# A change to a kernel

A Trainium2 kernel in raw Bass. Each change is traced through the code before it is run; then its result is given, and at the end why.

## The inputs

From the reference program:

~~~python
D_MODEL = 1024
BATCH = 1
SEQ = 512
DEPTH = 1
SB_HEADS = 8
SB_HEAD_DIM = 64
SB_WIDTH = SB_HEADS * SB_HEAD_DIM
SB_BLOCK = 128
GDN_HEADS = 4
GDN_HEAD_DIM = 128
GDN_WIDTH = GDN_HEADS * GDN_HEAD_DIM
GDN_CONV = 4
GDN_CHUNK = 64
D_MIX = SB_WIDTH + GDN_WIDTH
D_IN = 3 * SB_WIDTH + 4 * GDN_WIDTH + 2 * GDN_HEADS
PEER_HEADS = 8
PEER_NKEYS = 128
PEER_EXPERTS = PEER_NKEYS * PEER_NKEYS
PEER_DKEY = 256
PEER_HALF = PEER_DKEY // 2
PEER_TOPK = 16
PEER_TOKEN_BLOCK = 128
EPS = 1e-6
kernel_name = 'hybrid_stickbreak_gdn_peer'
_drawn_inputs = setup_inputs
def setup_inputs(seed: int = 0) -> dict:
    key = jax.random.key(seed)
    ks = jax.random.split(key, 17)
    f32 = jnp.float32
    L = DEPTH
    def nrm(k, shape, scale):
        return jax.random.normal(k, shape, f32) * scale
    def gain(k, shape):
        return 1.0 + 0.02 * jax.random.normal(k, shape, f32)
    dt = jnp.exp(jax.random.uniform(ks[8], (L, GDN_HEADS), f32, math.log(1e-3), math.log(1e-1)))
    return {
        'x': jax.random.normal(ks[0], (BATCH, SEQ, D_MODEL), f32),
        'norm1_g': gain(ks[1], (L, D_MODEL)),
        'w_in': nrm(ks[2], (L, D_MODEL, D_IN), D_MODEL ** -0.5),
        'sb_q_norm_g': gain(ks[3], (L, SB_HEAD_DIM)),
        'sb_k_norm_g': gain(ks[4], (L, SB_HEAD_DIM)),
        'sb_out_norm_g': gain(ks[5], (L, SB_HEAD_DIM)),
        'gdn_conv_w': nrm(ks[6], (L, GDN_CONV, 3 * GDN_WIDTH), GDN_CONV ** -0.5),
        'gdn_a_log': jnp.log(jax.random.uniform(ks[7], (L, GDN_HEADS), f32, 1.0, 16.0)),
        'gdn_dt_bias': dt + jnp.log(-jnp.expm1(-dt)),
        'gdn_out_norm_g': gain(ks[9], (L, GDN_HEAD_DIM)),
        'w_out': nrm(ks[10], (L, D_MIX, D_MODEL), D_MIX ** -0.5),
        'norm2_g': gain(ks[11], (L, D_MODEL)),
        'peer_w_q': nrm(ks[12], (L, D_MODEL, PEER_HEADS * PEER_DKEY), D_MODEL ** -0.5),
        'peer_keys1': nrm(ks[13], (L, PEER_HEADS, PEER_NKEYS, PEER_HALF), PEER_HALF ** -0.5),
        'peer_keys2': nrm(ks[14], (L, PEER_HEADS, PEER_NKEYS, PEER_HALF), PEER_HALF ** -0.5),
        'peer_u': nrm(ks[15], (L, PEER_EXPERTS, D_MODEL), D_MODEL ** -0.5),
        'peer_v': nrm(ks[16], (L, PEER_EXPERTS, D_MODEL), PEER_TOPK ** -0.5),
    }
def setup_inputs(seed=0):
    import zlib
    import numpy as np
    out = dict(_drawn_inputs(seed))
    spreads = {}
    factors = {'sb_q_norm_g': 5.552,
     'sb_k_norm_g': 6.448,
     'sb_out_norm_g': 3.399,
     'gdn_out_norm_g': 15.256,
     'norm2_g': 13.034}
    for name, (base, spread) in spreads.items():
        noise = np.random.default_rng([zlib.crc32(name.encode()), seed]).standard_normal(out[name].shape)
        drawn = base * np.exp(spread * noise) if base else spread * noise
        out[name] = __import__('jax').numpy.asarray(drawn.astype(out[name].dtype))
    for name, factor in factors.items():
        out[name] = (out[name] * factor).astype(out[name].dtype)
    return out
~~~

## The kernel

This version passes the check below. Parts that the changes do not touch are left out, as marked.

~~~python
import math
from contextlib import ExitStack
import concourse.bass as bass
from concourse import mybir
ALU = mybir.AluOpType
ACT = mybir.ActivationFunctionType
AX = mybir.AxisListType
F32 = mybir.dt.float32
I32 = mybir.dt.int32
U32 = mybir.dt.uint32
P = 128
D = 1024
T = 512
NT = T // P
DC = D // P
SBH, SBD = 8, 64
SBW = SBH * SBD
GH, GD = 4, 128
GW = GH * GD
CONV = 4
EPS = 1e-6
COL_GQ, COL_Z = 3 * SBW, 3 * SBW + 3 * GW
COL_AB = COL_Z + GW
PH, NKEYS, HALF, TOPK = 8, 128, 128, 16
KEY_BITS = 7
NS = 2 * PH
SEL = PH * TOPK
# ... lines 28 to 31 left out
GT = 2
NG = NT // GT
TG = GT * P
# ... lines 35 to 41 stand in the diff
WRING = [3, 2]
AT_ONCE = [4, 2, 1, 1]
# ... lines 44 to 46 left out
UH = 2
UK = UH * TOPK
NQ = P // UK
# ... lines 50 to 52 left out
CHOOSE_AT, CHOOSE_EVERY = SEL - 20, 14
LINKS = 13
def link_places():
# ... lines 56 to 67 stand in the diff
SOFT_BEFORE = 8
WEIGH_BEFORE, WEIGH_AFTER = [UK - 4, UK - 3, UK - 2], [1, 2, 3]
SOFT = {UK * (k + 1) - SOFT_BEFORE: k for k in range(UNITS)}
def spread(main, extra):
    out, j = [], 0
    for i, m in enumerate(main):
        out.append(m)
        want = len(extra) * (i + 1) // len(main)
        out += extra[j:want]
        j = want
    return out
# ... lines 79 to 81 left out
def unit_of(g, name, part, k):
    return 4 * BLOCKS[g].index(name) + 2 * part + k
def inverse(t):
    return [("bc", t, 0), ("kk", t, 0)] + [(kind, t, lv) for lv in range(NL) for kind in ("x", "y")]
# ... lines 86 to 91 left out
        for kind, behind in (("z", 0), ("r", ahead), ("o", ahead + 1), ("sp", 1)):
# ... lines 93 to 99 left out
def first_group():
    after = {0: [("ga", 0, 0)], 1: [("silu", 0, 0), ("ga", 0, 1)], 4: [("silu", 0, 3), ("sqr", 0, 0)],
# ... lines 102 to 130 stand in the diff
             11: [("sback", 2, 0), ("sback", 3, 0)]}
    for u in range(12):
        out.append(("proj", 1, u))
# ... lines 134 to 164 left out
    at = {}
# ... lines 166 to 182 left out
def banks_of(step, turn):
    kind, t, i = step
# ... lines 185 to 187 left out
    if kind in ("kk", "x", "mk", "nw", "os") or kind == "mix" and t < GT:
        return [a]
    if kind in ("qk", "y", "mv", "vn", "st"):
        return [b]
# ... lines 192 to 198 stand in the diff
        return [(a, b)[i if kind == "h2T" else "qs".index(kind)]]
    if kind in ("h2T", "q", "s"):
# ... lines 201 to 206 stand in the diff
def layer_kernel(nc, x, norm1_g, w_in, w_ab, sb_q_norm_g, sb_k_norm_g, sb_out_norm_g, gdn_conv_w, gdn_a_log,
                 gdn_dt_bias, gdn_out_norm_g, w_out, norm2_g, peer_w_q, keys_t, peer_u, peer_v, out):
# ... lines 209 to 211 left out
    w_q_d = peer_w_q[0].rearrange("(c p) n -> p c n", p=P)
# ... lines 213 to 225 left out
    with ExitStack() as ctx:
        def sb(name, shape, dt=F32):
# ... lines 228 to 230 left out
        arena = sb("arena", [P, 211 * KB])
        def at(kb, *shape):
            n = math.prod(shape)
            o = int(kb * KB)
            v = arena[:, o:o + n]
            if len(shape) == 2:
                v = v.rearrange("p (a b) -> p a b", a=shape[0])
            elif len(shape) == 3:
                v = v.rearrange("p (a b c) -> p a b c", a=shape[0], b=shape[1])
            return v
        xs = at(0, NT, D)
        S = at(189, GH, P)
        lv_mask = at(191, NL, P)
        sv = [at(194.5, GT, SBW), at(166, GT, SBW)]
# ... lines 245 to 247 left out
        wab = at(187.5, DC, 2 * GH)
        halo = at(187.75, 3 * GH, CONV - 1)
        rs_k, rq, rq2, brs, lnrs = (at(188 + 0.0625 * i, NT, GH) for i in range(5))
        xsc, xss = at(188.375, NT), at(188.5625, NT)
        ea, nea = at(188.4375, GH), at(188.5, GH)
        hT = [at(16, DC, TG), at(138, DC, TG)]
        wbuf = [[at(24 + 8 * i, DC, WCOLS) for i in range(3)], [at(146 + 8 * i, DC, WCOLS) for i in range(2)]]
        junk = [[at(16, D), at(20, D)], [at(170, D), at(174, D)]]
        diag = [at(126, GT, P), at(178, GT, P)]
        raw = [[at(138, TG + CONV - 1), at(139.03125, TG + CONV - 1)], [at(134, TG + CONV - 1), at(135.03125, TG + CONV - 1)]]
# ... lines 258 to 270 left out
        og = [at(182, GT, GW), at(134, GT, GW)]
# ... lines 272 to 279 left out
        mixT = [at(k, DC, P) for k in (203, 207, 118, 118)]
        h2 = at(102, D)
        w_out_s = [[at(48 + 4 * c, D) for c in range(DC)], [at(k, D) for k in (194.5, 198.5, 178, 110, 114, 162, 166, 170)]]
        w_q_h = [[at(k + 4 * c, NS * HALF // 2) for c in range(DC)] for k in (16, 138)]
        w_q_s = [at(138 + 8 * c, NS * HALF) for c in range(DC)]
        keysT = at(130, NS, NKEYS)
        UB, VB = 8, 10
# ... lines 287 to 295 stand in the diff
        dots, gel, wt = (at(91 + 0.5 * i, SEL) for i in range(3))
        eidT = [at(92.5 + 0.125 * i, UK).bitcast(U32) for i in range(2 * PH // UH)]
        wT = at(93.5, UK)
# ... lines 299 to 307 left out
        g2b = at(106, D)
        qs = [at(110, NS, P), at(122, NS, P)]
        h2T = [at(k, DC, P) for k in (118, 182, 118, 118)]
# ... lines 311 to 320 left out
        cwc = sb("cwc", [P, 3 * GH, CONV])
# ... lines 322 to 327 stand in the diff
        psum = ctx.enter_context(nc.psum_tensor("psum", [P, 8, 512], F32))
        bank = [psum[:, i] for i in range(8)]
        h2p = psum[:, 4:6].rearrange("p a b -> p (a b)")
        u_in = [sem(f"u_in{i}") for i in range(UB)]
        v_in = [sem(f"v_in{i}") for i in range(VB)]
        first_in = [sem(f"first_in{i}") for i in range(FIRST)]
        tail_in = [sem(f"tail_in{i}") for i in range(UB)]
        w_block_in = [[sem(f"w{g}{i}_in") for i in range(WRING[g])] for g in range(NG)]
        x_in = [sem(f"x{t}_in") for t in range(NT)]
# ... lines 337 to 344 stand in the diff
            "linked", "weighed", "gel_rdy", "z_clear", "y_half", "y_out", "last_out", "stored")}
        def filled(kind, t, i=0, slot=0):
            b, n = USE[kind, t, i, slot]
            return bank_full[b], n
        def read(kind, t, i=0, slot=0):
            b, n = USE[kind, t, i, slot]
            return bank_read[b], n
        def bank_for(kind, t, i=0, slot=0):
            return bank[USE[kind, t, i, slot][0]]
        def heads(v):
            return v.rearrange("p (h i) -> p h i", h=GH)
# ... lines 356 to 359 left out
        def linked(t, h, link):
            return s["linked"], CHOICES.index((t, h)) * LINKS + link + 1
        def of(g):
            return slice(g * GT, (g + 1) * GT)
# ... lines 364 to 377 stand in the diff
            return group, place, group * (UK // NQ) + place
        pars = [(cwc[:], gdn_conv_w),
                (abc[:, 0:GH], gdn_a_log[0].partition_broadcast(P)),
# ... lines 381 to 387 left out
        def _(sp):
            def w_block(g, b):
                block_ = BLOCK_COL[BLOCKS[g][b // 2]] // WCOLS + b % 2
                slot = b % WRING[g]
                if b >= WRING[g]:
                    sp.wait_ge(*filled("proj", g, 2 * (b - WRING[g]) + 1))
                sp.dma_start(wbuf[g][slot], w_in[block_]).then_inc(w_block_in[g][slot], 16)
            for t in range(GT):
                sp.dma_start(xs[:, t], x_d[:, t]).then_inc(x_in[t], 16)
            w_block(0, 0)
            sp.dma_start(g1c[:], norm1_g).then_inc(s["g1_in"], 16)
            sp.dma_start(wab, w_ab).then_inc(s["wab_in"], 16)
            for dst, src in pars:
                sp.dma_start(dst, src).then_inc(s["par_in"], 16)
            for b in range(1, NBLK):
# ... lines 403 to 408 stand in the diff
            sp.wait_ge(*filled("y", 1, NL - 1))
            for t in range(GT):
# ... lines 411 to 424 stand in the diff
            sp.wait_ge(*filled("ss", 1, 1))
            sp.dma_start(w_out_s[1][2], w_out_d[:, 2]).then_inc(s["wout_in"], 16)
            for t in range(GT, NT):
                sp.wait_ge(*filled("y", t, NL - 1))
                sp.wait_ge(*read("qk", t))
            for c in (3, 4):
                sp.dma_start(w_out_s[1][c], w_out_d[:, c]).then_inc(s["wout_in"], 16)
            sp.wait_ge(*filled("mk", 3))
# ... lines 433 to 443 left out
            sp.dma_start(keysT, keys_t[0].rearrange("a d n -> d a n")).then_inc(s["keys_in"], 16)
            sp.wait_ge(*filled("wo", 3, 1))
            for c in (3, 4, 5, 7):
                sp.dma_start(w_q_s[c], w_q_d[:, c]).then_inc(s["wq_in"], 16)
            for i in range(NT):
                for half in range(2 if i < NT - 1 else 1):
                    cols = slice(half * 512, (half + 1) * 512)
                    sp.wait_ge(s["y_out"], 2 * i + half + 1)
                    for q in range(NQ):
                        sp.dma_start(out_d[q * UK:(q + 1) * UK, i, cols], xs[q::NQ, i, cols]).then_inc(s["stored"], 16)
# ... lines 454 to 459 stand in the diff
                return pool.affine_select(out=dst, in_=src, compare_op=op, fill=fill, base=base,
                                          pattern=[[step, P]], channel_multiplier=cm)
            tri(ident[:], ones[:], ALU.is_equal, 0, 1, -1, 0.0).then_inc(s["ident_rdy"], 1)
# ... lines 463 to 492 left out
            pool.engine_nop().then_inc(s["consts"], 1)
            def gather_u(i, c):
# ... lines 495 to 507 stand in the diff
                    pool.wait_ge(s["wo_part"], n - FIRST + 1)
                elif n == FIRST + UB - 1:
                    pool.wait_ge(*filled("wo", 1, 1))
                if n >= FIRST + UB:
                    pool.wait_ge(s["u_free"], n - UB + 1)
# ... lines 513 to 515 left out
            def gather_v(k, j):
# ... lines 517 to 523 left out
                if TAIL <= n < TAIL + UB:
                    pool.wait_ge(s["u_free"], NT * SEL - UB + n - TAIL + 1)
                pool.indirect_dma_start(row, None, v_d,
                                        bass.IndirectOffsetOnAxis(ap=eidT[k % (2 * PH // UH)][:, at_:at_ + 1], axis=0)
                                        ).then_inc(landed, 16)
# ... lines 529 to 535 stand in the diff
                    pool.wait_ge(*filled("q", 1, 1))
                if EARLY_AT <= n < EARLY_AT + EARLY:
                    gather_v(*divmod(n - EARLY_AT, UK))
# ... lines 539 to 541 left out
        def _(pe):
# ... lines 543 to 547 left out
            def project(g, u):
                name, part, k = unit(g, u)
# ... lines 550 to 623 left out
            def delta(kind, t, i):
                g = t // GT
                tile_ = slice(t % GT * P, (t % GT + 1) * P)
                cols = [slice(h * P, (h + 1) * P) for h in range(GH)]
# ... lines 628 to 715 left out
            def step_(kind, t, i):
# ... lines 717 to 753 left out
                elif kind == "wo" and t == 1:
                    if i == 0:
                        both = [claim("wo", 1, half) for half in range(2)]
                        for a in range(2):
                            pe.wait_ge(*read("mix", 1, a))
                        for c in range(DC):
# ... lines 760 to 764 left out
                            if c < DC - 1:
                                mm.then_inc(s["wo_part"], 1)
                        mm.then_inc(filled("wo", 1, 1)[0], 1)
                elif kind == "wo":
                    ps = claim("wo", t, i)
                    for a in range(2):
                        pe.wait_ge(*read("mix", t, a))
                    if i == 0:
                        pe.wait_ge(s["wout_in"], 16 * DC * (t // GT + 1))
                    for c in range(DC):
                        mm = pe.matmul(ps, mixT[t][:, c], w_out_s[t // GT][c][:, i * 512:(i + 1) * 512], start=c == 0, stop=c == DC - 1)
# ... lines 776 to 782 stand in the diff
                elif kind == "q":
                    ps = claim("q", t, i)
# ... lines 785 to 795 stand in the diff
                    mm.then_inc(filled("q", t, i)[0], 1)
                elif kind == "s":
# ... lines 798 to 804 stand in the diff
                    delta(kind, t, i)
            def load_y(i):
# ... lines 807 to 811 left out
                for half in range(2):
                    pe.wait_ge(*read("wo", i, half))
# ... lines 814 to 850 left out
        def _(act):
# ... lines 852 to 862 left out
                    act.activation(gt2[:, tiles], gt2[:, tiles], ACT.Ln, bias=1.0).then_inc(s["gate_act"], 1)
# ... lines 864 to 872 left out
                    act.activation(lnrs[:, tiles], rs_k[:, tiles], ACT.Ln).then_inc(s["gate_act"], 1)
            def projected(g, u):
                name, part, k = unit(g, u)
# ... lines 876 to 884 left out
                else:
                    dst = sv[g] if name == "sv" else stage[name][g]
                    ins = act.copy(dst[:, k, part * WCOLS:(part + 1) * WCOLS], ps)
                ins.then_inc(read("proj", g, u)[0], 1)
            def silu(g, u):
                name, part, k = unit(g, u)
                n = UNITS_DONE.index(("proj", g, u))
                act.wait_ge(s["conv_done"], n + 1)
                dst = {"gk": gkT, "gq": gqT, "gv": gvT}[name][g][:, 2 * part + k]
                act.activation(dst, conv[g][n % 2], ACT.Silu).then_inc(s["silu_done"], 1)
            def attention(kind, t, i):
                n, g = STICKS.index((t, i)), t // GT
# ... lines 897 to 903 stand in the diff
                        act.wait_ge(s["r_ps"], n - 1)
# ... lines 905 to 910 left out
                    act.activation(e, e, ACT.Ln, bias=1.0).then_inc(s["l_rdy"], 1)
# ... lines 912 to 916 left out
                else:
                    hs, n = step_heads(t, i), AT_ONCE[t]
                    act.wait_ge(*filled("o", t, i))
                    act.copy(osb[g][:, t % GT].rearrange("p (h d) -> p h d", d=SBD)[:, hs[0]:hs[-1] + 1:2],
                             bank_for("o", t, i)[:, 0:n * SBD].rearrange("p (h d) -> p h d", d=SBD)).then_inc(read("o", t, i)[0], 1)
            def step_(kind, t, i):
                g = t // GT
                if kind == "xsq":
                    if t:
# ... lines 926 to 936 stand in the diff
                    act.wait_ge(*filled("ht", t, i))
                    act.activation(hT[t][:, i], bank_for("ht", t, i)[:, 0:TG], ACT.Copy, scale=g1c[:, i:i + 1]).then_inc(read("ht", t, i)[0], 1)
                elif kind == "proj":
# ... lines 940 to 959 left out
                elif kind == "sback":
                    act.wait_ge(*filled("sback", t, i))
                    act.activation((skT if i else sqT)[g][:, :, t % GT * P:(t % GT + 1) * P], heads(bank_for("sback", t, i)), ACT.Copy,
                                   scale=sgc[:, i:i + 1]).then_inc(read("sback", t, i)[0], 1)
# ... lines 964 to 992 left out
                elif kind == "os":
                    act.wait_ge(*filled("os", t))
# ... lines 995 to 997 left out
                    act.copy(og[g][:, t % GT], bank_for("os", t)).then_inc(read("os", t)[0], 1)
                elif kind == "osn":
                    act.drain()
                    act.activation(osb_sq[t], osb[g] if t >= GT else osb[g][:, t], ACT.Square).then_inc(s["osq_rdy"], 1)
                elif kind == "mix":
# ... lines 1003 to 1008 stand in the diff
                elif kind == "h2T":
                    act.wait_ge(*filled("h2T", t, i))
                    if t == 1 and i == 0:
                        act.wait_ge(s["u_free"], FIRST)
                    elif t and i == 0:
                        act.wait_ge(*filled("q", t - 1, 3))
                    act.copy(h2T[t][:, 4 * i:4 * i + 4], heads(bank_for("h2T", t, i))).then_inc(read("h2T", t, i)[0], 1)
                elif kind == "q":
                    act.wait_ge(*filled("q", t, i))
# ... lines 1018 to 1028 stand in the diff
                v = gates[k * UK // SEL % 2][:, k * UK % SEL:k * UK % SEL + UK]
                act.wait_ge(*linked(k * UH // PH, k * UH % PH + UH - 1, 7))
                act.activation(v, v, ACT.Exp).then_inc(s["e_out"], 1)
            def finish(i):
                for half in range(2):
                    if half:
                        act.wait_ge(s["v_free"], SEL * (i + 1))
                    else:
# ... lines 1037 to 1043 stand in the diff
                    for b in (4, 5):
                        act.wait_ge(bank_read[b], BEFORE_USES[b])
                for half in range(2):
                    ins = act.copy(bank[4 + half], h2[:, half * 512:(half + 1) * 512])
                ins.then_inc(s["h2p_rdy"], 1)
            def gelu(k):
                c = slice(k % (SEL // UK) * UK, (k % (SEL // UK) + 1) * UK)
                act.wait_ge(s["u_free"], (k + 1) * UK)
# ... lines 1052 to 1073 left out
        def _(dve):
            def rsqrt(dst, v, n, add):
                t = st[:, 2, 0:dst.shape[-1]]
                w = st[:, 1, 0:dst.shape[-1]]
                dve.tensor_scalar(w, v, n, add, ALU.mult, ALU.add)
                dve.drain()
                dve.tensor_scalar(dst.bitcast(I32), w.bitcast(I32), 1, None, ALU.arith_shift_right)
                dve.drain()
                dve.tensor_scalar(dst.bitcast(I32), dst.bitcast(I32), -1.0, float(0x5F3759DF), ALU.mult, ALU.add)
                dve.drain()
                for _ in range(3):
                    dve.tensor_tensor(t, dst, dst, ALU.mult)
                    dve.drain()
                    dve.scalar_tensor_tensor(t, t, -0.5, w, ALU.mult, ALU.mult)
# ... lines 1088 to 1101 stand in the diff
                    for i in range(2):
                        dve.wait_ge(*filled("mix", 1, i))
                for k in range(GT):
                    ins = dve.tensor_scalar(diag[g][:, k], ident[:], xsc[:, n + k:n + k + 1], None, ALU.mult)
                ins.then_inc(s["diag_rdy"], 1)
            def conv_unit(g, u):
                name, part, k = unit(g, u)
# ... lines 1109 to 1136 left out
                    dve.scalar_tensor_tensor(gt2[:, tiles], gt1[:, tiles], -1.0, gt1[:, tiles], ALU.mult, ALU.min).then_inc(s["gate_dve"], 1)
# ... lines 1138 to 1159 left out
            def lengths(g, i):
# ... lines 1161 to 1165 left out
                dst = (rq if i else rs_k)[:, of(g)].rearrange("p t h -> p (t h)")
# ... lines 1167 to 1173 left out
            def norm_heads(v, sq, extra):
                if len(v.shape) == 3:
                    v, sq = (a.rearrange("p t (h d) -> p (t h) d", d=SBD) for a in (v, sq))
                else:
                    v, sq = (a.rearrange("p (h d) -> p h d", d=SBD) for a in (v, sq))
                n = v.shape[1]
                ss, rs = st[:, 3, 0:n], st[:, 0, 0:n]
# ... lines 1181 to 1196 left out
            def delta(kind, t, i):
# ... lines 1198 to 1203 left out
                    dve.tensor_tensor(decT[t], heads(bank_for("bc", t)), causal_add[:].unsqueeze(1).to_broadcast([P, GH, P]), ALU.add
                                      ).then_inc(read("bc", t)[0], 1)
                    dve.wait_ge(s["silu_done"], 12 * g + 4)
                    dve.wait_ge(*filled("bc", t, 0, 1))
                    dve.tensor_tensor(kbT[t], gkT[g][:, :, tile_], heads(bank_for("bc", t, 0, 1)), ALU.mult
                                      ).then_inc(read("bc", t, 0, 1)[0], 1)
# ... lines 1210 to 1212 left out
                    dve.tensor_tensor(AT_[t], heads(bank_for("kk", t)), decT[t], ALU.mult).then_inc(read("kk", t)[0], 1)
# ... lines 1214 to 1217 left out
                    dve.tensor_tensor(attnT[t], heads(bank_for("qk", t)), decT[t], ALU.mult).then_inc(read("qk", t)[0], 1)
# ... lines 1219 to 1249 left out
                elif kind == "st":
# ... lines 1251 to 1254 left out
                    dve.tensor_tensor(S, S, heads(bank_for("st", t)), ALU.add).then_inc(read("st", t)[0], 1)
                    dve.drain()
                    dve.engine_nop().then_inc(s["s_rdy"], 1)
                elif kind == "on":
                    both = t < GT
                    n = GH + SBH if both else GH
# ... lines 1261 to 1268 stand in the diff
                    if both:
                        dve.wait_ge(s["osq_rdy"], t + 1)
                        dve.tensor_reduce(st[:, 3, GH:n], osb_sq[t].rearrange("p (h d) -> p h d", h=SBH), AX.X, ALU.add)
# ... lines 1272 to 1274 left out
                    if both:
                        v = osb[g][:, t % GT].rearrange("p (h d) -> p h d", h=SBH)
# ... lines 1277 to 1282 stand in the diff
                        ins = dve.scalar_tensor_tensor(og[g][:, t % GT, c], og[g][:, t % GT, c], rs[:, h:h + 1], ztok[g][:, t % GT, c],
                                                       ALU.mult, ALU.mult)
                    ins.then_inc(s["on_rdy"], 1)
            def norm2(t):
                xt = xs[:, t]
                if t >= 1:
                    dve.wait_ge(s["h2p_rdy"], t)
# ... lines 1290 to 1300 stand in the diff
                    scale_x(t)
                elif kind == "proj" and unit(t, i)[0] in CHANNELS:
# ... lines 1303 to 1307 left out
                elif kind == "sn":
                    dve.wait_ge(s["sq_rdy"], NORMED.index(("sn", t, i)) + 1)
                    v, sq = stage["sk" if i else "sq"][g], squares[g]
                    if g == 0:
                        v, sq = v[:, t], sq[:, t]
                    norm_heads(v, sq, 1.0 if i else SBD ** -0.5).then_inc(s["snorm"], 1)
# ... lines 1314 to 1317 left out
                    norm_heads(osb[g] if t >= GT else osb[g][:, t], osb_sq[t], 1.0).then_inc(s["osn_rdy"], 1)
                elif kind == "add":
# ... lines 1320 to 1338 stand in the diff
                    for a in range(2):
# ... lines 1340 to 1421 left out
                dve.tensor_tensor_reduce(row, row, h2p, 1.0, 0.0, ALU.mult, ALU.add, dots[:, c:c + 1]).then_inc(s["u_free"], 1)
# ... lines 1423 to 1438 left out
def kernel(**inputs):
# ... lines 1440 to 1453 left out
    for name in ("x", "norm1_g", "w_in", "w_ab", "sb_q_norm_g", "sb_k_norm_g", "sb_out_norm_g", "gdn_conv_w", "gdn_a_log",
# ... lines 1455 to 1457 left out
        args.append(nc.dram_tensor(f"in_{name}", v.shape, _mybir.dt.from_np(v.dtype), kind="ExternalInput").ap())
# ... lines 1459 to 1462 left out
~~~

## The check

Each version is built for the chip and then run in the instruction-level simulator with its race detector on. The run must end, and the outputs must be finite and agree with the reference within bounds. A version can fail by a data race, a semaphore race, a deadlock, NaN or inf, wrong values, a read of memory that it has not written, or a refusal by the build. The simulator fills memory that was never written with NaN and refuses most reads of bytes that still belong to an earlier tile.

## Change 1, to the kernel above

~~~diff
--- before.py
+++ after.py
@@ -35,7 +35,7 @@
 BLOCK_COL = {"gq": COL_GQ, "gk": COL_GQ + GW, "gv": COL_GQ + 2 * GW, "z": COL_Z,
              "sq": 0, "sk": SBW, "sv": 2 * SBW}
 CHANNELS = ("gq", "gk", "gv")
-BLOCKS = [["gk", "gq", "gv", "z", "sk", "sq", "sv"], ["sk", "sq", "sv", "gk", "gq", "gv", "z"]]
+BLOCKS = [["gk", "gq", "gv", "sk", "sq", "sv", "z"], ["sk", "sq", "sv", "gk", "gq", "gv", "z"]]
 WCOLS = 256
 NBLK = 2 * len(BLOCKS[0])
 NUNIT = 2 * NBLK
@@ -56,12 +56,12 @@
     at = {}
     first = {(i, h): (i - 1) * SEL + CHOOSE_AT + CHOOSE_EVERY * h for i in range(1, NT) for h in range(PH)}
     first.update({(0, h): 24 + CHOOSE_EVERY * (h - 3) for h in range(3, PH)})
-    first[0, 2] = 9
+    first[0, 2] = 11
     for choice, n in first.items():
         for link in range(LINKS):
             at.setdefault(n + link, []).append(choice + (link,))
     for link in range(LINKS):
-        at.setdefault(1 + link // 2, []).append((0, 1, link))
+        at.setdefault(2 + link // 2, []).append((0, 1, link))
     return at
 LINK_AT = link_places()
 CHOICES = [(0, 0)] + sorted({choice[:2] for links in LINK_AT.values() for choice in links})
@@ -102,29 +102,31 @@
              5: [("ss", 0, 0), ("silu", 0, 4), ("ga", 0, 2)], 8: [("silu", 0, 7), ("sqr", 0, 1)],
              9: [("ss", 0, 1), ("silu", 0, 8)],
              10: [("silu", 0, 9), ("qk", 0, 0), ("qk", 1, 0)], 13: [("mv", 0, 0)], 14: [("mv", 1, 0), ("mk", 0, 0)],
-             15: [("mk", 1, 0)], 18: [("sn", 0, 1)], 19: [("sn", 1, 1)], 20: [("sback", 0, 1)],
-             21: [("sback", 1, 1)], 22: [("sn", 0, 0)], 23: [("sn", 1, 0)], 24: [("sback", 0, 0)], 25: [("sback", 1, 0)]}
-    head, late = [], []
+             15: [("mk", 1, 0), ("sn", 0, 1)], 16: [("sn", 1, 1)], 17: [("sback", 0, 1)], 18: [("sback", 1, 1), ("sn", 0, 0)],
+             19: [("sn", 1, 0)], 20: [("sback", 0, 0)], 21: [("sback", 1, 0), ("z", 0, 0), ("z", 0, 1)],
+             22: [("sp", 0, 0), ("r", 0, 0), ("sp", 0, 1), ("nw", 0, 0)], 23: [("r", 0, 1), ("vn", 0, 0), ("o", 0, 0)],
+             24: [("o", 0, 1), ("osn", 0, 0), ("os", 0, 0), ("st", 0, 0)], 25: [("on", 0, 0)],
+             26: [("mix", 0, 0), ("og", 0, 0)], 27: [("mix", 0, 1), ("nw", 1, 0)]}
+    first, second = inverse(0), inverse(1)
+    out = [("xsq", 0, 0), ("xsc", 0, 0)] + [("ht", 0, i) for i in range(DC)]
     for u in range(NUNIT):
-        at = head if u <= 5 else late
-        at.append(("proj", 0, u))
-        at += after[u] if u in after else [("silu", 0, u - 1)] if 1 <= u <= 12 else []
-    chains = []
-    for a, b in zip(inverse(0), inverse(1)):
-        chains += [a, b]
-    out = [("xsq", 0, 0), ("xsc", 0, 0)] + [("ht", 0, i) for i in range(DC)] + head + spread(late, chains)
-    out += [("z", 0, 0), ("z", 0, 1), ("nw", 0, 0), ("sp", 0, 0), ("r", 0, 0), ("vn", 0, 0), ("sp", 0, 1), ("r", 0, 1),
-            ("o", 0, 0), ("os", 0, 0), ("o", 0, 1), ("osn", 0, 0), ("on", 0, 0), ("nw", 1, 0), ("st", 0, 0),
-            ("z", 1, 0), ("z", 1, 1), ("sp", 1, 0), ("sp", 1, 1), ("mix", 0, 0), ("mix", 0, 1), ("r", 1, 0),
-            ("wo", 0, 0), ("add", 0, 0), ("wo", 0, 1), ("add", 0, 1), ("n2", 0, 0), ("vn", 1, 0), ("z", 1, 2),
-            ("os", 1, 0), ("st", 1, 0), ("h2T", 0, 0), ("h2T", 0, 1), ("r", 1, 1), ("sp", 1, 2), ("z", 1, 3), ("q", 0, 0),
-            ("sp", 1, 3), ("s", 0, 0), ("choose", 0, 0), ("o", 1, 0), ("o", 1, 1), ("r", 1, 2), ("o", 1, 2),
-            ("r", 1, 3), ("o", 1, 3), ("osn", 1, 0), ("on", 1, 0)]
-    out += [("q", 0, 1), ("s", 0, 1), ("mix", 1, 0), ("mix", 1, 1), ("wo", 1, 0), ("wo", 1, 1), ("add", 1, 0), ("add", 1, 1),
-            ("n2", 1, 0), ("xsq", 1, 0), ("q", 0, 2), ("s", 0, 2)]
-    return out + [("h2T", 1, 0), ("h2T", 1, 1), ("q", 1, 0), ("s", 1, 0), ("q", 1, 1), ("s", 1, 1)]
-HELD = {("st", 1, 0): 1, ("add", 1, 0): 8, ("add", 1, 1): 8, ("n2", 1, 0): 8}
+        out.append(("proj", 0, u))
+        out += after[u] if u in after else [("silu", 0, u - 1)] if 1 <= u <= 12 else []
+        out += first[u - 6:u - 5] if u >= 6 else []
+        out += second[u - 7:u - 6] if u >= 7 else []
+    out += [("wo", 0, 0), ("add", 0, 0), ("wo", 0, 1), ("add", 0, 1), ("n2", 0, 0), ("vn", 1, 0), ("z", 1, 0),
+            ("os", 1, 0), ("sp", 1, 0), ("z", 1, 1), ("h2T", 0, 0), ("h2T", 0, 1), ("st", 1, 0), ("sp", 1, 1), ("q", 0, 0),
+            ("r", 1, 0), ("s", 0, 0), ("choose", 0, 0), ("z", 1, 2), ("r", 1, 1), ("o", 1, 0), ("z", 1, 3), ("o", 1, 1),
+            ("sp", 1, 2), ("r", 1, 2), ("sp", 1, 3), ("o", 1, 2), ("r", 1, 3), ("o", 1, 3), ("osn", 1, 0), ("on", 1, 0), ("og", 1, 0),
+            ("q", 0, NQ), ("s", 0, NQ), ("mix", 1, 0), ("mix", 1, 1), ("wo", 1, 0), ("wo", 1, 1), ("add", 1, 0), ("add", 1, 1),
+            ("n2", 1, 0), ("q", 0, 1), ("s", 0, 1), ("xsq", 1, 0)]
+    return out + [("h2T", 1, 0), ("h2T", 1, 1), ("q", 1, 0), ("q", 1, 1), ("s", 1, 0), ("s", 1, 1), ("q", 0, 2), ("s", 0, 2)]
+HELD = {("st", 1, 0): 0, ("on", 1, 0): 0, ("og", 1, 0): 0, ("add", 1, 0): 8, ("add", 1, 1): 8, ("n2", 1, 0): 10}
 LAST_QUERIES = {26: ("q", 0, 3), 27: ("s", 0, 3), 28: ("q", 1, 2), 29: ("s", 1, 2), 30: ("q", 1, 3), 31: ("s", 1, 3)}
+def queries(t, i):
+    if t == 0 and i in (0, NQ):
+        return range(2 * (i // NQ), 2 * (i // NQ) + 2)
+    return range(4 * i, 4 * i + 4)
 def second_group():
     out = [("ht", 1, i) for i in range(DC)]
     norms = {5: [("sn", 2, 1)], 7: [("sback", 2, 1)], 8: [("sback", 3, 1)], 9: [("sn", 2, 0)],
@@ -192,7 +194,7 @@
     if kind == "z":
         return [(STICKS.index((t, i)) % 3) + (0 if t < GT else 1)]
     if kind == "o":
-        return [3 if t < GT else 0]
+        return [7 if t == 0 else 3 if t == 1 else 0]
     if kind == "wo" and t < GT:
         return [(a, b)[i]]
     if t == 0 and (kind == "h2T" or kind in ("q", "s") and i == 0):
@@ -201,6 +203,8 @@
         return [turn % 4]
     if kind in ("mix", "wo") or kind == "sback" and t >= GT:
         return [2 + turn % 2]
+    if t == 0 and kind == "proj" and i >= 22:
+        return [2 + i % 2]
     if kind in ("ht", "proj", "ss", "sback") or kind == "ga" and i != 1:
         return [turn % 4 if t == 0 or kind == "sback" else 2 + turn % 2]
     return []
@@ -287,9 +291,9 @@
         TAIL = NT * SEL - UK
         v_row = [at(16 + 4 * i if i < 8 else 203 + 4 * (i - 8), D) for i in range(VB)]
         u_row = [at(48 + 4 * i, D) for i in range(UB)]
-        FIRST = 8
-        first_row = [at(k, D) for k in (122, 126, 174, 80, 84, 170, 178, 182)]
-        EARLY, EARLY_AT = 8, 29
+        FIRST = 9
+        first_row = [at(k, D) for k in (203, 174, 80, 84, 122, 126, 170, 178, 182)]
+        EARLY, EARLY_AT = 10, 24
         zrows = [at(80, UK * ZG), at(84.5, UK * ZG)]
         eid = [at(89 + 0.5 * i, SEL).bitcast(U32) for i in range(2)]
         gates = [at(90 + 0.5 * i, SEL) for i in range(2)]
@@ -322,6 +326,7 @@
         abc = sb("abc", [P, 2 * GH])
         st = sb("st", [P, 4, 32])
         quarter = st[:, 3, 32 - NQ:]
+        eps, ss0, xss2, xroot = st[:, 0, 16:17], st[:, 0, 17:18], st[:, 0, 20:20 + NT], st[:, 0, 24:24 + NT]
         ab = sb("ab", [P, NT, 2 * GH])
         gt = sb("gt", [P, 10, NT, GH])
         g_, beta, ngc, egc, nbe, ekd, etot, gt1, gt2, gt3 = (gt[:, i] for i in range(10))
@@ -337,8 +342,8 @@
         bank_full = [sem(f"bank{b}_full") for b in range(8)]
         bank_read = [sem(f"bank{b}_read") for b in range(8)]
         s = {n: sem(n) for n in (
-            "ident_rdy", "consts", "g1_in", "par_in", "wab_in", "wout_in", "wo_part", "wq_in", "keys_in", "g2_in",
-            "xss_rdy", "diag_rdy", "conv_done", "silu_done", "gsq_rdy", "rs_rdy", "gate_dve", "gate_act",
+            "ident_rdy", "consts", "g1_in", "par_in", "wab_in", "wout_in", "wo_part", "wq_in", "wq_far_in", "keys_in", "g2_in",
+            "xss_rdy", "eps_rdy", "x0_rdy", "root_rdy", "ss0_rdy", "xss2_rdy", "root2_rdy", "diag_rdy", "conv_done", "silu_done", "gsq_rdy", "rs_rdy", "gate_dve", "gate_act",
             "sq_rdy", "snorm", "qd_rdy", "decT_add", "dec_rdy", "s_rdy", "on_rdy", "osq_rdy", "osn_rdy",
             "l_rdy", "sp_rdy", "r_ps",
             "h2_rdy", "h2p_rdy", "e_out", "u_free", "v_free",
@@ -364,14 +369,14 @@
         def u_place(n):
             if n < FIRST:
                 return first_row[n], first_in[n], 1
-            return u_row[n % UB], u_in[n % UB], (n - FIRST) // UB + 1
+            return u_row[(n - FIRST) % UB], u_in[(n - FIRST) % UB], (n - FIRST) // UB + 1
         def v_place(n):
             m = n - TAIL
             if m < 0:
                 return v_row[n % VB], v_in[n % VB], n // VB + 1, n - VB + 1
             s_, turn_ = m % (VB + UB), m // (VB + UB)
             if s_ < UB:
-                return u_row[s_], tail_in[s_], turn_ + 1, n - VB - UB + 1 if turn_ else 0
+                return u_row[(NT * SEL + s_ - FIRST) % UB], tail_in[s_], turn_ + 1, n - VB - UB + 1 if turn_ else 0
             return v_row[s_ - UB], v_in[s_ - UB], TAIL // VB + turn_ + 1, n - VB - UB + 1
         def unit_rows(j):
             group, place = j % NQ, j // NQ
@@ -403,6 +408,7 @@
                 w_block(0, b)
             for t in range(GT, NT):
                 sp.dma_start(xs[:, t], x_d[:, t]).then_inc(x_in[t], 16)
+            sp.dma_start(keysT, keys_t[0].rearrange("a d n -> d a n")).then_inc(s["keys_in"], 16)
             for c in range(5, DC):
                 sp.dma_start(w_out_s[0][c], w_out_d[:, c]).then_inc(s["wout_in"], 16)
             sp.wait_ge(*filled("y", 0, NL - 1))
@@ -411,14 +417,13 @@
                 sp.wait_ge(*read("qk", t))
             for c in range(5):
                 sp.dma_start(w_out_s[0][c], w_out_d[:, c]).then_inc(s["wout_in"], 16)
+            sp.wait_ge(*filled("os", 0))
+            sp.dma_start(g2b, norm2_g[0].partition_broadcast(P)).then_inc(s["g2_in"], 16)
             sp.wait_ge(*filled("proj", 0, NUNIT - 1))
             sp.wait_ge(*filled("sback", 1, 0))
             for half in range(2):
                 for c in range(DC):
-                    sp.dma_start(w_q_h[half][c], w_q_d[:, c, half * NS // 2 * HALF:(half + 1) * NS // 2 * HALF]).then_inc(s["wq_in"], 16)
-            sp.dma_start(keysT, keys_t[0].rearrange("a d n -> d a n")).then_inc(s["keys_in"], 16)
-            sp.wait_ge(*filled("os", 0))
-            sp.dma_start(g2b, norm2_g[0].partition_broadcast(P)).then_inc(s["g2_in"], 16)
+                    sp.dma_start(w_q_h[half][c], w_q_d[:, c, half * NS // 2 * HALF:(half + 1) * NS // 2 * HALF]).then_inc(s["wq_far_in" if half else "wq_in"], 16)
             sp.wait_ge(*filled("q", 1, 3))
             for b in range(NBLK):
                 w_block(1, b)
@@ -454,6 +459,7 @@
             sp.wait_ge(s["stored"], 16 * 2 * NQ * NT)
         @block.gpsimd
         def _(pool):
+            pool.memset(eps, EPS).then_inc(s["eps_rdy"], 1)
             pool.memset(ones[:], 1.0)
             pool.drain()
             def tri(dst, src, op, base, cm, step, fill):
@@ -495,13 +501,16 @@
                 n = i * SEL + c
                 if c % TOPK == 0:
                     pool.wait_ge(*linked(i, c // TOPK, 11))
-                if n == 0:
+                if n == 1:
+                    pool.wait_ge(*filled("z", 1, SBH // AT_ONCE[1] - 1))
+                elif n == 2:
+                    pool.wait_ge(*filled("os", 1))
+                    pool.wait_ge(*filled("st", 1))
+                elif n == 4:
                     pool.wait_ge(*filled("o", 1, SBH // AT_ONCE[1] - 1))
-                elif n == 3:
-                    pool.wait_ge(*filled("st", 1))
-                elif n == 5:
+                elif n == 6:
                     pool.wait_ge(s["on_rdy"], 2)
-                elif n == 6:
+                elif n == 7:
                     for half in range(2):
                         pool.wait_ge(*filled("mix", 1, half))
                 elif FIRST <= n < FIRST + UB - 1:
@@ -529,7 +538,7 @@
             for n in range(NT * SEL + LAG):
                 if n < NT * SEL:
                     gather_u(*divmod(n, SEL))
-                if n == UK // 2:
+                if n == FIRST + UB:
                     pool.memset(zrows[0], 0.0)
                     pool.memset(zrows[1], 0.0).then_inc(s["z_clear"], 1)
                 if n == EARLY_AT:
@@ -776,7 +785,7 @@
                     mm.then_inc(filled("wo", t, i)[0], 1)
                 elif kind == "h2T":
                     ps = claim("h2T", t, i)
-                    pe.wait_ge(s["h2_rdy"], t + 1)
+                    pe.wait_ge(s["h2_rdy"], 2 * t + i + 1)
                     for c in range(4):
                         mm = pe.transpose(ps[:, c * P:(c + 1) * P], h2[:, (4 * i + c) * P:(4 * i + c + 1) * P], ident[:])
                     mm.then_inc(filled("h2T", t, i)[0], 1)
@@ -785,11 +794,11 @@
                     if i == 0:
                         for a in range(2):
                             pe.wait_ge(*read("h2T", t, a))
-                    if i % 2 == 0:
-                        pe.wait_ge(s["wq_in"], 16 * DC * (3 if t >= GT else 1 + i // 2))
-                    for j in range(4 * i, 4 * i + 4):
+                    if i in (0, 2):
+                        pe.wait_ge(s["wq_far_in" if i and t < GT else "wq_in"], 16 * DC * (2 if t >= GT else 1))
+                    for j in queries(t, i):
                         for c in range(DC):
-                            w = w_q_s[c] if t >= GT else w_q_h[i // 2][c]
+                            w = w_q_s[c] if t >= GT else w_q_h[j // (NS // 2)][c]
                             at_ = j if t >= GT else j % (NS // 2)
                             mm = pe.matmul(ps[:, j % 4 * P:(j % 4 + 1) * P], w[:, at_ * HALF:(at_ + 1) * HALF], h2T[t][:, c],
                                            start=c == 0, stop=c == DC - 1)
@@ -798,7 +807,7 @@
                     ps = claim("s", t, i)
                     pe.wait_ge(*read("q", t, i))
                     pe.wait_ge(s["keys_in"], 16 * (t // GT + 1))
-                    for j in range(4 * i, 4 * i + 4):
+                    for j in queries(t, i):
                         mm = pe.matmul(ps[:, j % 4 * NKEYS:(j % 4 + 1) * NKEYS], qs[t % 2][:, j], keysT[:, j], start=True, stop=True)
                     mm.then_inc(filled("s", t, i)[0], 1)
                 elif kind in ("bc", "kk", "qk", "x", "y", "mk", "mv", "nw", "vn", "os", "st"):
@@ -897,7 +906,7 @@
                 width = (t + 1) * AT_ONCE[t] * P
                 if kind == "z":
                     e = ez[g][n % 2][:, 0:width]
-                    if n == 0:
+                    if n in (0, 2):
                         act.preload_act_table_set("natural_log_exp_and_others")
                     act.wait_ge(*filled("z", t, i))
                     if n >= 2 and g == 0:
@@ -926,11 +935,39 @@
                         for i in range(2):
                             act.wait_ge(*filled("mix", 1, i))
                         act.wait_ge(s["u_free"], FIRST)
+                    if t == 0:
+                        act.preload_act_table_set("natural_log_exp_and_others")
                     for k in range(0 if t else 1, GT):
                         n = GT * t + k
                         act.wait_ge(x_in[n], 16)
                         ins = act.activation(junk[t][k], xs[:, n], ACT.Square, accum_out=xss[:, n:n + 1])
                     ins.then_inc(s["xss_rdy"], 1)
+                elif kind == "xsc":
+                    v = slice(GT * t, GT * t + GT)
+                    if t == 0:
+                        act.wait_ge(s["eps_rdy"], 1)
+                        act.wait_ge(s["x0_rdy"], 1)
+                    act.drain()
+                    act.activation(xroot[:, v], xss[:, v], ACT.Ln, bias=eps, scale=1.0 / D)
+                    act.drain()
+                    act.activation(xroot[:, v], xroot[:, v], ACT.Exp, scale=-0.5).then_inc(s["root_rdy"], 1)
+                elif kind == "add":
+                    if t == 0:
+                        act.wait_ge(*read("wo", t, i))
+                        act.activation(h2[:, i * 512:(i + 1) * 512], xs[:, t, i * 512:(i + 1) * 512], ACT.Square,
+                                       accum_out=xss2[:, 0:1] if i else ss0).then_inc(s["xss2_rdy" if i else "ss0_rdy"], 1)
+                    elif i:
+                        for half in range(2):
+                            act.wait_ge(*read("wo", t, half))
+                        act.activation(mixT[t].rearrange("p c q -> p (c q)"), xs[:, t], ACT.Square, accum_out=xss2[:, t:t + 1]
+                                       ).then_inc(s["xss2_rdy"], 1)
+                elif kind == "n2":
+                    if t == 0:
+                        act.wait_ge(s["ss0_rdy"], 2)
+                    act.drain()
+                    act.activation(xroot[:, t:t + 1], xss2[:, t:t + 1], ACT.Ln, bias=eps if t else ss0, scale=1.0 / D)
+                    act.drain()
+                    act.activation(xroot[:, t:t + 1], xroot[:, t:t + 1], ACT.Exp, scale=-0.5).then_inc(s["root2_rdy"], 1)
                 elif kind == "ht":
                     if t == 0 and i == 0:
                         act.wait_ge(s["g1_in"], 16)
@@ -1003,6 +1040,7 @@
                     act.wait_ge(*filled("mix", t, i))
                     if t == 3 and i == 0:
                         act.wait_ge(*filled("wo", 2, 1))
+                        act.drain()
                     gain = ggc[:] if i else sgc[:, 2:3]
                     act.activation(mixT[t][:, 4 * i:4 * i + 4], heads(bank_for("mix", t, i)), ACT.Copy, scale=gain
                                    ).then_inc(read("mix", t, i)[0], 1)
@@ -1018,11 +1056,15 @@
                     if t >= 2:
                         act.wait_ge(*linked(t - 2, PH - 1, 3))
                     elif t == 1 and i == 0:
-                        act.wait_ge(s["u_free"], 2)
-                    act.copy(qs[t % 2][:, 4 * i:4 * i + 4], heads(bank_for("q", t, i))).then_inc(read("q", t, i)[0], 1)
+                        act.wait_ge(s["u_free"], 6)
+                    js = queries(t, i)
+                    act.copy(qs[t % 2][:, js[0]:js[-1] + 1], heads(bank_for("q", t, i))[:, js[0] % 4:js[-1] % 4 + 1]
+                             ).then_inc(read("q", t, i)[0], 1)
                 elif kind == "s":
                     act.wait_ge(*filled("s", t, i))
-                    act.copy(qs[t % 2][:, 4 * i:4 * i + 4], heads(bank_for("s", t, i))).then_inc(read("s", t, i)[0], 1)
+                    js = queries(t, i)
+                    act.copy(qs[t % 2][:, js[0]:js[-1] + 1], heads(bank_for("s", t, i))[:, js[0] % 4:js[-1] % 4 + 1]
+                             ).then_inc(read("s", t, i)[0], 1)
                     if t == 0 and i == 0:
                         load_h2(0)
             def soft(k):
@@ -1037,7 +1079,7 @@
                         act.wait_ge(s["y_half"], i + 1)
                     act.copy(xs[:, i, half * 512:(half + 1) * 512], bank[6 + half]).then_inc(s["y_out"], 1)
             def load_h2(i):
-                act.wait_ge(s["h2_rdy"], i + 1)
+                act.wait_ge(s["h2_rdy"], 2 * (i + 1))
                 if i:
                     act.wait_ge(s["u_free"], i * SEL)
                 else:
@@ -1088,14 +1130,27 @@
                     dve.drain()
                     dve.scalar_tensor_tensor(dst, t, 1.5, dst, ALU.add, ALU.mult)
                     dve.drain()
+            def polish(dst, seed, w):
+                t = st[:, 2, 0:dst.shape[-1]]
+                dve.scalar_tensor_tensor(t, seed, -0.5, w, ALU.mult, ALU.mult)
+                dve.drain()
+                dve.tensor_tensor(t, t, seed, ALU.mult)
+                dve.drain()
+                dve.scalar_tensor_tensor(dst, t, 1.5, seed, ALU.add, ALU.mult)
+                dve.drain()
             def scale_x(g):
                 n = GT * g
                 if g == 0:
                     dve.wait_ge(x_in[0], 16)
-                    dve.tensor_tensor_reduce(junk[0][0], xs[:, 0], xs[:, 0], 1.0, 0.0, ALU.mult, ALU.add, xss[:, 0:1])
+                    dve.tensor_tensor_reduce(junk[0][0], xs[:, 0], xs[:, 0], 1.0, 0.0, ALU.mult, ALU.add, xss[:, 0:1]
+                                             ).then_inc(s["x0_rdy"], 1)
                 dve.wait_ge(s["xss_rdy"], g + 1)
                 dve.drain()
-                rsqrt(xsc[:, n:n + GT], xss[:, n:n + GT], 1.0 / D, EPS)
+                w = st[:, 1, 0:GT]
+                dve.tensor_scalar(w, xss[:, n:n + GT], 1.0 / D, EPS, ALU.mult, ALU.add)
+                dve.drain()
+                dve.wait_ge(s["root_rdy"], g + 1)
+                polish(xsc[:, n:n + GT], xroot[:, n:n + GT], w)
                 if g == 0:
                     dve.wait_ge(s["ident_rdy"], 1)
                 else:
@@ -1261,8 +1316,6 @@
                     ss, rs = st[:, 3, 0:GH], st[:, 0, 0:GH]
                     dve.wait_ge(*read("os", t))
                     dve.wait_ge(s["rs_rdy"], 2 * g + 2)
-                    for u in range(unit_of(g, "z", 0, 0), unit_of(g, "z", 1, 1) + 1):
-                        dve.wait_ge(*read("proj", g, u))
                     dve.drain()
                     dve.tensor_reduce(ss, heads(og_sq[t]), AX.X, ALU.add)
                     dve.drain()
@@ -1277,6 +1330,12 @@
                         dve.tensor_tensor(v, v, st[:, 0, GH:n].unsqueeze(2).to_broadcast([P, SBH, SBD]), ALU.mult
                                           ).then_inc(s["osn_rdy"], 1)
                     dve.tensor_tensor(rs, rs, rq[:, t], ALU.mult)
+                    if not both:
+                        delta("og", t, 0)
+                elif kind == "og":
+                    rs = st[:, 0, 0:GH]
+                    for part in range(2):
+                        dve.wait_ge(*read("proj", g, unit_of(g, "z", part, t % GT)))
                     dve.drain()
                     for h in range(GH):
                         c = slice(h * GD, (h + 1) * GD)
@@ -1290,11 +1349,16 @@
                     dve.wait_ge(*filled("h2T", t - 1, 1))
                 if t == 0:
                     dve.wait_ge(s["g2_in"], 16)
+                dve.wait_ge(s["xss2_rdy"], t + 1)
+                w = st[:, 1, 0:1]
+                dve.scalar_tensor_tensor(w, xss2[:, t:t + 1], 1.0 / D, eps if t else ss0, ALU.mult, ALU.add)
                 dve.drain()
-                dve.tensor_tensor_reduce(h2, xt, xt, 1.0, 0.0, ALU.mult, ALU.add, st[:, 3, 0:1])
-                dve.drain()
-                rsqrt(st[:, 0, 0:1], st[:, 3, 0:1], 1.0 / D, EPS)
-                dve.scalar_tensor_tensor(h2, xt, st[:, 0, 0:1], g2b, ALU.mult, ALU.mult).then_inc(s["h2_rdy"], 1)
+                dve.wait_ge(s["root2_rdy"], t + 1)
+                polish(st[:, 0, 0:1], xroot[:, t:t + 1], w)
+                for half in range(2):
+                    cols = slice(half * 512, (half + 1) * 512)
+                    dve.scalar_tensor_tensor(h2[:, cols], xt[:, cols], st[:, 0, 0:1], g2b[:, cols], ALU.mult, ALU.mult
+                                             ).then_inc(s["h2_rdy"], 1)
             def step_(kind, t, i):
                 g = t // GT
                 if kind == "xsc":
@@ -1320,19 +1384,22 @@
                     dve.wait_ge(*filled("wo", t, i))
                     xv = xs[:, t, i * 512:(i + 1) * 512]
                     dve.tensor_tensor(xv, xv, bank_for("wo", t, i), ALU.add).then_inc(read("wo", t, i)[0], 1)
+                    if t == 0 and i == 0:
+                        dve.wait_ge(s["ss0_rdy"], 1)
+                        dve.tensor_scalar(ss0, ss0, 1.0 / D, EPS, ALU.mult, ALU.add).then_inc(s["ss0_rdy"], 1)
                 elif kind == "n2":
                     norm2(t)
                 elif kind == "choose":
                     for link in range(LINKS):
                         choose(0, 0, link)
-                elif kind in ("bc", "kk", "qk", "x", "y", "st", "on"):
+                elif kind in ("bc", "kk", "qk", "x", "y", "st", "on", "og"):
                     delta(kind, t, i)
             def choose(t, h, link):
                 c = slice(h * TOPK, (h + 1) * TOPK)
                 scores = [qs[t % 2][:, 2 * h + a] for a in range(2)]
                 into_id = eid[t % 2]
                 if link == 0:
-                    dve.wait_ge(*read("s", t, h // 2))
+                    dve.wait_ge(*read("s", t, NQ if (t, h) == (0, 1) else h // 2))
                 else:
                     dve.wait_ge(*linked(t, h, link - 1))
                 if link == 0:
~~~

### Trace

1. Hunks in order.
- `BLOCKS[0]`: z moves last. Group 0 units become gk 0-3, gq 4-7, gv 8-11, sk 12-15, sq 16-19, sv 20-23, z 24-27.
- `link_places`: choice (0,2) starts at 11, (0,1) at 2.
- `first_group`: attention and delta steps of tile 0 move inside the projection loop; new kind "og"; ("q",0,0) splits into i=0 and i=NQ=4; `HELD` changes.
- `banks_of`: ("o",0) to bank 7; proj units 22-27 of group 0 to banks 2, 3.
- `FIRST` 9, `first_row` at 203, 174, 80, 84, 122, 126, 170, 178, 182; `EARLY` 10 at 24.
- `eps`, `ss0`, `xss2`, `xroot` in `st[:, 0, 16:28]`; seven new semaphores.
- `u_place`, `v_place`: slots shifted by `FIRST`.
- sp: `keysT` and `g2b` loads earlier; `wq_far_in`.
- pool: `eps` memset, gather waits, later `zrows` memset.
- pe: `h2_rdy`, `wq` counts, `queries`.
- act: table preloads, "xsc", "add", "n2", a drain.
- dve: `polish`, "og", `norm2` in halves, `choose`.

2. Do the re-placed steps follow their producers? ("sn",0,1) at u=15 needs sk units 12 and 14: done. ("sn",0,0) at u=18 normalises `v[:, 0]`, written by units 16 and 18 (k=0); ("sn",1,0) at 19 needs 17, 19. ("o",0,0) at 23 needs sv 20-23. ("og",0,0) at 26 waits `read("proj", g, unit_of(g,"z",part,0))` = units 24, 26; tile 1 waits on 25, 27. These replace the removed z waits of "on". `inverse` has 2+2·NL steps; `NL` is left out, and u=6..27 offers 22 places for `first`, 21 for `second`. With NL near 6, `first` ends at u=19, ahead of ("nw",0,0) at 22.

3. Does anything overwrite the new scalars in `st[:, 0]`? `norm_heads` takes `rs = st[:, 0, 0:n]`, n at most GT·SBH = 16, columns 0-15. "on" uses n = 12. `eps` is column 16, `ss0` 17, `xss2` 20-23, `xroot` 24-27. No overlap. `quarter` lies in row 3.

4. Does `rs = st[:, 0, 0:GH]` survive from "on" to "og"? ("on",0,0) at u=25, then proj 26 (z, not in `CHANNELS`) and ("mix",0,0), then ("og",0,0). Inverse steps use other buffers. For tile 1 the two are adjacent and both held at 0. ("mix",0,1), which needs `on_rdy`, comes at u=27, after "og". No DVE writer of columns 0-3 lies between.

5. First norm. ACT "xsc" for t=0 waits `eps_rdy` and `x0_rdy` (DVE's `xss[:, 0:1]`), drains after its own Square into `xss[:, 1:2]`, and runs Ln, drain, Exp into `xroot[:, 0:2]`. DVE waits `root_rdy` g+1. exp(-0.5·ln(ss/D+EPS)) is the rsqrt; `polish` gives seed·(1.5 − 0.5·w·seed²), one Newton step. The Trainium skill's page "ScalarE: Activation LUTs" puts exp and ln together in `natural_log_exp_and_others` with Square-type fillers, and gives exp about 165 ULP; one step squares that error away.

6. Reuse of `xroot`: ACT ("n2",0) writes column 24, last read by DVE `scale_x(0)`; ACT has since waited on "ht" banks, which need `diag_rdy`. `xroot[:, 2:4]` from ("xsc",1) is rewritten at ("n2",2) long after the "ht" chain of group 1. Ordered both times.

7. Second norm, t=0. ACT squares half 0 into `ss0` (`ss0_rdy`=1); DVE makes ss0/D+EPS (`ss0_rdy`=2); ACT waits for 2 and uses it as the Ln bias with `xss2[:, 0]/D`. DVE forms the same `w`, reading `ss0` that it wrote itself; between lie the half-1 add and the wait on `xss2_rdy`. ACT's junk goes to `h2`; DVE writes `h2` after `xss2_rdy` 1 and `ss0_rdy` 1. `xss2_rdy` counts once per tile (i=1), so t+1 is right. For t≥1 DVE reads `eps` behind `xss2_rdy`, from ACT, which waited `eps_rdy`.

8. ACT's junk into `mixT[t]` for t≥1 waits `read("wo", t, half)` for both halves, so PE has finished reading it. mixT[1] is 207-211; `v_row[9]` is 203+4 = 207. With `EARLY`=10, `gather_v` for n=9 writes 207 at loop n=33. Is it ordered after ACT's ("add",1,1) write? `pool.wait_ge(*filled("q", 1, 1))` at n=24 closes it: that bank needs `read("h2T",1,·)`, from ACT after `h2_rdy` 3-4, after `xss2_rdy` 2. `v_row[8]` = 203 = `first_row[0]`; ACT's ("h2T",1,0) waits `u_free` ≥ 9 on the same chain. mixT[2], mixT[3] share 118 with h2T[2], h2T[3]; the new `act.drain()` separates the tile-2 junk from ("mix",3,0), and h2T writes follow the "n2" drains.

9. `h2_rdy`: two increments per tile; PE waits 2t+i+1 (1, 2, 3, 4 … 8), `load_h2` waits 2(i+1). Consistent.

10. Queries: `queries(0,0)`={0,1}, `queries(0,4)`={2,3}, `queries(0,1)`={4..7}; all 16 covered with `LAST_QUERIES`. `wq_in` gets 8·16=128 from half 0, `wq_far_in` 128 from half 1; i=4 uses j//8=0, already awaited at i=0. For t≥2 the wait is 256 after eight `w_q_s` loads. Head 1 needs j=2,3 and waits `read("s",0,NQ)`. ACT's i=0 copy reads only PSUM columns 0-255, all written.

11. U slots. n=9 → slot 0, count 1; n=16 → slot 7, after `filled("wo",1,1)`; n=17 → slot 0, waits `u_free` ≥ 10, which is n=9. `wo_part` ≥ n−8 matches `w_out_s[0][n-9]` at 48+4c. Tail: n=511 uses (502)%8=6; tail s=0 uses 503%8=7, last held by n=504, and waits `u_free` ≥ 505. Matches.

12. First rows. n=0 writes 203 (mixT[0]) with only `linked(0,0,11)`, which follows ("s",0,0), h2T, n2, add, wo: closed. n=2,3 at 80, 84 wait "os"/"st" of tile 1; n=4,5 at 122, 126 wait "o"; `qs[1]` covers 122-130, and ACT waits `u_free` ≥ 6. `zrows` at 80-89 are cleared at n=17, after `gather_u(17)` waited `u_free` ≥ 10 > 4. n=8 writes 182 = `og[0]`, behind the mix waits at n=7. Row 174's earlier tenant is in left-out lines.

13. Can a cycle form? DVE dot 1 needs ("z",1,3); dot 6 needs `on_rdy` 2, held at 0; ("wo",1) needs no U rows beyond dot 0's. ("add",1,·) at 8 precedes dot 9, whose gather needs only `wo_part`. ("n2",1) at 10 feeds ("h2T",1,0), which wants `u_free` 9. ("s",0,4) precedes link place 2; ("s",0,1) on PE needs nothing from DVE's `norm2(1)`, only ACT's part of tile 1's norm behind the adds at 8, and precedes place 11. PE's ("q",0,2) now follows ("h2T",1,·); head 4 starts at 24+14=38, after n2 at 10. No cycle in the printed lines.

14. sp moves. `keysT` at 130-138 now loads with no wait; `raw[0]` starts at 138, `raw[1]` and `og[1]` at 134 belong to group 1, after ("s",1,3). Other tenants of 130-138 are in left-out lines. `g2b` keeps its `filled("os",0)` wait; ("os",0) at u=24 needs no later load. h2 at 102 and bank 7 for ("o",0) depend on left-out `claim` and layout lines.

15. Weighing. Every printed count agrees, and no fault is certain. The riskiest new access is `gather_v` into 207 against ACT's junk Square in `mixT[1]`, closed by `pool.wait_ge(*filled("q", 1, 1))`. Residual risk sits in unprinted layout (130, 174, 102) and merge order, a data race first, a deadlock second. The forecast is a pass.

Verdict before the run: it passes the check (chance of passing: 60 in 100).

### Result

The version passed the check.

## Why change 1 passed

A near version failed with a data race:

~~~text
RaceCondition: Single-core race (core 0)
WRITE(arena) without proper synchronization with prior op WRITE(arena) that updates wq_in to 192, but this WRITE only waited on wq_in >= 128. The prior op is SDMA packets on HWDGE queue of SP (qSPDynamicHW) engines 0,1,2,3,4,5,6,7,8,9,10,11,12,13,14,15 (#80 on engine 0).
Prior Instruction I-174 :  SP DMACopy out=[dt.float32@arena_set+47616:[[54016, 128], [1, 2048]]] in=[dt.float32@in_peer_w_q_set+1572864:[[2048, 128], [1, 2048]]] queue=qSPDynamicHW mode=Copy oob_is_err=True cce_op=AluOpType.bypass single_packet=False ant_dge_precooked=True  update:S[wq_in]+=16
[cut]
~~~

From that version to this one:

~~~diff
--- before.py
+++ after.py
@@ -255,6 +255,4 @@
         xsc, xss = at(188.375, NT), at(188.5625, NT)
         ea, nea = at(188.4375, GH), at(188.5, GH)
-        eps, ss0 = at(188.625, 1), at(188.640625, 1)
-        xss2, xroot = at(188.65625, NT), at(188.6875, NT)
         hT = [at(16, DC, TG), at(138, DC, TG)]
         wbuf = [[at(24 + 8 * i, DC, WCOLS) for i in range(3)], [at(146 + 8 * i, DC, WCOLS) for i in range(2)]]
@@ -329,4 +327,5 @@
         st = sb("st", [P, 4, 32])
         quarter = st[:, 3, 32 - NQ:]
+        eps, ss0, xss2, xroot = st[:, 0, 16:17], st[:, 0, 17:18], st[:, 0, 20:20 + NT], st[:, 0, 24:24 + NT]
         ab = sb("ab", [P, NT, 2 * GH])
         gt = sb("gt", [P, 10, NT, GH])
@@ -1042,4 +1041,5 @@
                     if t == 3 and i == 0:
                         act.wait_ge(*filled("wo", 2, 1))
+                        act.drain()
                     gain = ggc[:] if i else sgc[:, 2:3]
                     act.activation(mixT[t][:, 4 * i:4 * i + 4], heads(bank_for("mix", t, i)), ACT.Copy, scale=gain
~~~

The fragile place is where the new norm scalars live. All but `ss0` are used through tile 3, and `eps, ss0, xss2, xroot = st[:, 0, 16:17], ...` keeps them out of `arena`.

The near version placed them from `at(188.625, 1)` to `at(188.6875, NT)`. The message's row of 54016 elements is 211·256, so its destination offset 47616 is 186·256. That is `w_q_s[6]`, at 138+8·6 = 186, covering 186 to 194; the source offset 1572864 = 6·128·2048 confirms chunk 6. I-174 therefore overwrites all four scalars. The other line that differs, `act.drain()`, adds no wait on `wq_in`, so it does not remove this race.

The later write is cut from the message. It is likely ScalarE's `xss2` or `xroot` write for tile 2 or 3, which had seen only `wq_in >= 128`, not 192.

The message gives the rule: two writes to the same bytes need an order. The Trainium skill's page "DMA: Bandwidth & Descriptors" agrees that only the full completion count shows a DMA has landed. The code adds that the lifetimes overlap: the load would replace `eps`, and the scalars would corrupt weights (not run).

`xsc` and `xss` still lie in that range in the passing kernel. Their last use feeds group 1's `diag`, upstream of SP's `filled("ss", 1, 1)`, which likely precedes the unprinted load.

The simulator pass settles nothing about the chip.

The trace in hindsight. Step 3 decided it by checking `st[:, 0, 16:28]` against the printed writers, though step 15 ranked another access riskiest and `w_q_s[6]` was never considered.

Step 5, "Square-type fillers": the page names relu, copy, identity and abs.

Step 14, "loads with no wait": SP first passes `w_block(0, 13)`, which waits `filled("proj", 0, 21)`.

Step 2's "NL near 6" was a guess. `lv_mask` at 191 below `sv[0]` at 194.5 leaves room for 7, which would end `first` at u=21, still before 22.

Steps 3, 4 and 12 to 14 rested partly on left-out lines. The pass settles the doubts on 130, 174, 102, bank 7 and merge order for the simulator only.

To carry over. When a change adds small scalars to a hand-laid arena, check their bytes against every buffer loaded over that range up to their last use. Neighbouring scalars may be safe there only because their use ends earlier.
